# Overlapping the softmax heads of the prompt attention on ScalarE and VectorE, and moving the pool-tail steps inside the projection matmuls

A Trainium2 kernel in raw Bass, reviewed for correctness before it was run.

## The reference

~~~python
import math
import jax
import jax.numpy as jnp
from jax import lax
import numpy as np
D_MODEL = 2048
BATCH = 1
SEQ = 512
DEPTH = 1
DEC_BATCH = 8
DEC_SEQ = 4
PAST_LEN = 4096
PAGE_SIZE = 128
MIX_A = D_MODEL // 2
MIX_B = D_MODEL - MIX_A
GDN_HEADS = 8
GDN_DK = MIX_A // GDN_HEADS
GDN_DV = MIX_A // GDN_HEADS
QK_W = GDN_HEADS * GDN_DK
QKV_W = 2 * QK_W + GDN_HEADS * GDN_DV
CONV_W = 4
CHUNK = 64
POOL_WINDOWS = (2, 4, 8, 16)
POOL_GROUPS = len(POOL_WINDOWS)
POOL_CH = MIX_B // POOL_GROUPS
POOL_BUF = max(POOL_WINDOWS) - 1
N_MEM = 256
X_HEADS = 4
X_HEAD_DIM = D_MODEL // X_HEADS
EPS = 1e-6
COL_ZA = QKV_W
COL_A = COL_ZA + GDN_HEADS * GDN_DV
COL_B = COL_A + GDN_HEADS
COL_U = COL_B + GDN_HEADS
COL_ZB = COL_U + MIX_B
IN_COLS = COL_ZB + MIX_B
kernel_name = "hymba_gdn_pool_memxattn_step"
def rmsnorm(x, g):
    xf = x.astype(jnp.float32)
    y = xf * lax.rsqrt(jnp.mean(xf * xf, axis=-1, keepdims=True) + EPS) * g.astype(jnp.float32)
    return y.astype(x.dtype)
def l2norm(x):
    xf = x.astype(jnp.float32)
    return xf * lax.rsqrt(jnp.sum(xf * xf, axis=-1, keepdims=True) + EPS)
def short_conv(x, buf, w):
    t_len = x.shape[1]
    ext = jnp.concatenate([buf.astype(x.dtype), x], axis=1)
    y = sum(ext[:, j:j + t_len] * w[j] for j in range(CONV_W))
    return jax.nn.silu(y), ext[:, ext.shape[1] - (CONV_W - 1):]
def gated_delta_rule(q, k, v, g, beta, s0, chunk):
    bsz, t_len, n_h, _ = q.shape
    dv = v.shape[-1]
    n_c = t_len // chunk
    def blocks(a):
        a = a.astype(jnp.float32).reshape((bsz, n_c, chunk, n_h) + a.shape[3:])
        return jnp.moveaxis(a, (1, 3), (0, 2))
    qc, kc, vc, bc = blocks(q), blocks(k), blocks(v), blocks(beta)
    gc = jnp.cumsum(blocks(g), axis=-1)
    kb = kc * bc[..., None]
    vb = vc * bc[..., None]
    idx = jnp.arange(chunk)
    incl = idx[:, None] >= idx[None, :]
    strict = idx[:, None] > idx[None, :]
    diff = gc[..., :, None] - gc[..., None, :]
    decay_incl = jnp.exp(jnp.where(incl, diff, -jnp.inf))
    decay_strict = jnp.where(strict, decay_incl, 0.0)
    low = jnp.einsum('nbhik,nbhjk->nbhij', kb, kc) * decay_strict
    eye = jnp.eye(chunk, dtype=jnp.float32)
    t_inv = lax.linalg.triangular_solve(low + eye, jnp.broadcast_to(eye, low.shape),
                                        left_side=True, lower=True, unit_diagonal=True)
    u = jnp.einsum('nbhij,nbhjv->nbhiv', t_inv, vb)
    w = jnp.einsum('nbhij,nbhjk->nbhik', t_inv, kb * jnp.exp(gc)[..., None])
    a_intra = jnp.einsum('nbhik,nbhjk->nbhij', qc, kc) * decay_incl
    def step(s, xs):
        q_, k_, u_, w_, g_, a_ = xs
        v_new = u_ - jnp.einsum('bhck,bhkv->bhcv', w_, s)
        o = (jnp.einsum('bhck,bhkv->bhcv', q_ * jnp.exp(g_)[..., None], s)
             + jnp.einsum('bhij,bhjv->bhiv', a_, v_new))
        g_last = g_[..., -1]
        k_dec = k_ * jnp.exp(g_last[..., None] - g_)[..., None]
        s = s * jnp.exp(g_last)[..., None, None] + jnp.einsum('bhck,bhcv->bhkv', k_dec, v_new)
        return s, o
    s_fin, o = lax.scan(step, s0.astype(jnp.float32), (qc, kc, u, w, gc, a_intra))
    o = jnp.moveaxis(o, (0, 2), (1, 3)).reshape(bsz, t_len, n_h, dv)
    return o, s_fin
def multiscale_pool(u, buf, pos0, pool_w, pool_scale):
    bsz, t_len, c = u.shape
    ext = jnp.concatenate([buf.astype(u.dtype), u], axis=1)
    cs = jnp.cumsum(ext.astype(jnp.float32), axis=1)
    cs = jnp.concatenate([jnp.zeros((bsz, 1, c), jnp.float32), cs], axis=1)
    pos = pos0 + jnp.arange(t_len)
    outs = []
    for gi, win in enumerate(POOL_WINDOWS):
        sl = slice(gi * POOL_CH, (gi + 1) * POOL_CH)
        hi = cs[:, POOL_BUF + 1:POOL_BUF + 1 + t_len, sl]
        lo = cs[:, POOL_BUF + 1 - win:POOL_BUF + 1 - win + t_len, sl]
        cnt = jnp.minimum(win, pos + 1).astype(jnp.float32)[None, :, None]
        d = (hi - lo) / cnt - u[:, :, sl].astype(jnp.float32)
        outs.append(jnp.einsum('btc,cd->btd', d.astype(u.dtype), pool_w[gi]))
    y = jnp.concatenate(outs, axis=-1) * pool_scale
    return y, ext[:, ext.shape[1] - POOL_BUF:]
def memory_kv(mem, norm_mem, w_ck, w_cv):
    bsz, n_mem, _ = mem.shape
    hm = rmsnorm(mem, norm_mem)
    mk = (hm @ w_ck).reshape(bsz, n_mem, X_HEADS, X_HEAD_DIM)
    mv = (hm @ w_cv).reshape(bsz, n_mem, X_HEADS, X_HEAD_DIM)
    return mk, mv
def hybrid_layer(x, mem_k, mem_v, s0, conv_buf, pool_buf, pos0, chunk,
                 norm_mix, w_in, conv_w, a_log, dt_bias, gdn_norm, pool_w, pool_scale, w_out,
                 norm_cross, w_cq, w_co):
    bsz, t_len, _ = x.shape
    h = rmsnorm(x, norm_mix)
    proj = h @ w_in
    qkv, conv_new = short_conv(proj[..., :QKV_W], conv_buf, conv_w)
    q = l2norm(qkv[..., :QK_W].reshape(bsz, t_len, GDN_HEADS, GDN_DK)) * (GDN_DK ** -0.5)
    k = l2norm(qkv[..., QK_W:2 * QK_W].reshape(bsz, t_len, GDN_HEADS, GDN_DK))
    v = qkv[..., 2 * QK_W:].reshape(bsz, t_len, GDN_HEADS, GDN_DV)
    z_a = proj[..., COL_ZA:COL_A].reshape(bsz, t_len, GDN_HEADS, GDN_DV)
    beta = jax.nn.sigmoid(proj[..., COL_B:COL_U].astype(jnp.float32))
    g = -jnp.exp(a_log.astype(jnp.float32)) * jax.nn.softplus(
        proj[..., COL_A:COL_B].astype(jnp.float32) + dt_bias.astype(jnp.float32))
    o, s_new = gated_delta_rule(q, k, v, g, beta, s0, chunk)
    o_a = (rmsnorm(o.astype(x.dtype), gdn_norm) * jax.nn.silu(z_a)).reshape(bsz, t_len, MIX_A)
    pooled, pool_new = multiscale_pool(proj[..., COL_U:COL_ZB], pool_buf, pos0, pool_w, pool_scale)
    o_b = pooled * jax.nn.silu(proj[..., COL_ZB:])
    x = x + jnp.concatenate([o_a, o_b], axis=-1) @ w_out
    h2 = rmsnorm(x, norm_cross)
    qx = (h2 @ w_cq).reshape(bsz, t_len, X_HEADS, X_HEAD_DIM)
    scores = jnp.einsum('bthd,bmhd->bhtm', qx, mem_k).astype(jnp.float32) * (X_HEAD_DIM ** -0.5)
    probs = jax.nn.softmax(scores, axis=-1).astype(x.dtype)
    ctx = jnp.einsum('bhtm,bmhd->bthd', probs, mem_v).reshape(bsz, t_len, D_MODEL)
    x = x + ctx @ w_co
    return x, s_new, conv_new, pool_new
def setup_inputs(seed: int = 0) -> dict:
    key = jax.random.key(seed)
    ks = jax.random.split(key, 26)
    f32 = jnp.float32
    n_l = DEPTH
    def nrm(k, shape, scale):
        return jax.random.normal(k, shape, f32) * scale
    def gain(k, shape):
        return 1.0 + 0.02 * jax.random.normal(k, shape, f32)
    dt = jnp.exp(jax.random.uniform(ks[11], (n_l, GDN_HEADS), f32, math.log(1e-3), math.log(1e-1)))
    dt_bias = dt + jnp.log(-jnp.expm1(-dt))
    a_log = jnp.log(jax.random.uniform(ks[12], (n_l, GDN_HEADS), f32, 1.0, 16.0))
    return {
        "x_prompt": nrm(ks[0], (BATCH, SEQ, D_MODEL), 1.0),
        "x_sample": nrm(ks[1], (DEC_BATCH, DEC_SEQ, D_MODEL), 1.0),
        "mem_prompt": nrm(ks[2], (BATCH, N_MEM, D_MODEL), 1.0),
        "cache_mem_k": nrm(ks[3], (n_l, DEC_BATCH, N_MEM, X_HEADS, X_HEAD_DIM), 1.0),
        "cache_mem_v": nrm(ks[4], (n_l, DEC_BATCH, N_MEM, X_HEADS, X_HEAD_DIM), 1.0),
        "state_delta": nrm(ks[5], (n_l, DEC_BATCH, GDN_HEADS, GDN_DK, GDN_DV), 0.1),
        "state_conv": nrm(ks[6], (n_l, DEC_BATCH, CONV_W - 1, QKV_W), 1.0),
        "state_pool": nrm(ks[7], (n_l, DEC_BATCH, POOL_BUF, MIX_B), 1.0),
        "norm_mix": gain(ks[8], (n_l, D_MODEL)),
        "w_in": nrm(ks[9], (n_l, D_MODEL, IN_COLS), D_MODEL ** -0.5),
        "conv_w": nrm(ks[10], (n_l, CONV_W, QKV_W), CONV_W ** -0.5),
        "a_log": a_log,
        "dt_bias": dt_bias,
        "gdn_norm": gain(ks[13], (n_l, GDN_DV)),
        "pool_w": nrm(ks[14], (n_l, POOL_GROUPS, POOL_CH, POOL_CH), POOL_CH ** -0.5),
        "pool_scale": gain(ks[15], (n_l, MIX_B)),
        "w_out": nrm(ks[16], (n_l, D_MODEL, D_MODEL), D_MODEL ** -0.5),
        "norm_mem": gain(ks[17], (n_l, D_MODEL)),
        "norm_cross": gain(ks[18], (n_l, D_MODEL)),
        "w_cq": nrm(ks[19], (n_l, D_MODEL, D_MODEL), D_MODEL ** -0.5),
        "w_ck": nrm(ks[20], (n_l, D_MODEL, D_MODEL), D_MODEL ** -0.5),
        "w_cv": nrm(ks[21], (n_l, D_MODEL, D_MODEL), D_MODEL ** -0.5),
        "w_co": nrm(ks[22], (n_l, D_MODEL, D_MODEL), D_MODEL ** -0.5),
        "norm_final": gain(ks[23], (D_MODEL,)),
    }
def reference(x_prompt, x_sample, mem_prompt, cache_mem_k, cache_mem_v, state_delta, state_conv,
              state_pool, norm_mix, w_in, conv_w, a_log, dt_bias, gdn_norm, pool_w, pool_scale,
              w_out, norm_mem, norm_cross, w_cq, w_ck, w_cv, w_co, norm_final):
    xp, xs = x_prompt, x_sample
    bp, tp, _ = xp.shape
    ts = xs.shape[1]
    chunk_p = min(CHUNK, tp)
    mk_l, mv_l, dp_l, cp_l, pp_l, ds_l, cs_l, ps_l = [], [], [], [], [], [], [], []
    for l in range(DEPTH):
        lw = dict(norm_mix=norm_mix[l], w_in=w_in[l], conv_w=conv_w[l], a_log=a_log[l],
                  dt_bias=dt_bias[l], gdn_norm=gdn_norm[l], pool_w=pool_w[l],
                  pool_scale=pool_scale[l], w_out=w_out[l], norm_cross=norm_cross[l],
                  w_cq=w_cq[l], w_co=w_co[l])
        mk_p, mv_p = memory_kv(mem_prompt, norm_mem[l], w_ck[l], w_cv[l])
        xp, d_p, c_p, p_p = hybrid_layer(
            xp, mk_p, mv_p,
            jnp.zeros((bp, GDN_HEADS, GDN_DK, GDN_DV), jnp.float32),
            jnp.zeros((bp, CONV_W - 1, QKV_W), xp.dtype),
            jnp.zeros((bp, POOL_BUF, MIX_B), xp.dtype),
            0, chunk_p, **lw)
        xs, d_s, c_s, p_s = hybrid_layer(
            xs, cache_mem_k[l], cache_mem_v[l], state_delta[l], state_conv[l], state_pool[l],
            PAST_LEN, ts, **lw)
        mk_l.append(mk_p); mv_l.append(mv_p); dp_l.append(d_p); cp_l.append(c_p); pp_l.append(p_p)
        ds_l.append(d_s); cs_l.append(c_s); ps_l.append(p_s)
    y_prompt = rmsnorm(xp, norm_final)
    y_sample = rmsnorm(xs, norm_final)
    return (y_prompt, y_sample, jnp.stack(mk_l), jnp.stack(mv_l), jnp.stack(dp_l), jnp.stack(cp_l),
            jnp.stack(pp_l), jnp.stack(ds_l), jnp.stack(cs_l), jnp.stack(ps_l))
_drawn_inputs = setup_inputs
def setup_inputs(seed=0):
    import zlib
    import numpy as np
    out = dict(_drawn_inputs(seed))
    spreads = {}
    factors = {'gdn_norm': 7.543,
     'pool_scale': 8.0,
     'norm_mem': 2.824,
     'norm_cross': 8.0,
     'norm_final': 2.868}
    for name, (base, spread) in spreads.items():
        noise = np.random.default_rng([zlib.crc32(name.encode()), seed]).standard_normal(out[name].shape)
        drawn = base * np.exp(spread * noise) if base else spread * noise
        out[name] = jnp.asarray(drawn.astype(out[name].dtype))
    for name, factor in factors.items():
        out[name] = (out[name] * factor).astype(out[name].dtype)
    return out
~~~

## The kernel before

This version passed the check below.

Parts that the change does not touch are left out, as marked.

~~~python
from contextlib import ExitStack
import numpy as np
import concourse.bass as bass
from concourse import mybir
F32 = mybir.dt.float32
F32R = mybir.dt.float32r
ALU = mybir.AluOpType
ACT = mybir.ActivationFunctionType
AX_X = mybir.AxisListType.X
P = 128
D = 2048
KT = D // P
SEQ = 512
NB, NT = 8, 4
NS = NB * NT
TOK = SEQ + NS
HALF = TOK // 2
HEADS = 8
MEM = 256
XH, XD = 4, 512
DT = XD // P
MIX = 1024
QKV = 3 * MIX
NQKV = QKV // P
COL_A = 4 * MIX
COL_U = COL_A + 2 * HEADS
COL_ZB = COL_U + MIX
WINDOWS = (2, 4, 8, 16)
NG = 4
BUF = 15
EPS = 1e-6
CH = SEQ // P
LEVELS = 7
CSEG = 3 + NT
EXTN = 3 + SEQ + NB * CSEG
YN = EXTN - 3
USEG = BUF + NT
UN = BUF + SEQ + NB * USEG
NTILE = 128
C_ID, C_ONE, C_INCL, C_LEV = 0, 128, 256, 384
C_SINCL = C_LEV + LEVELS * P
C_SL1, C_SL2, C_BM = C_SINCL + 32, C_SINCL + 64, C_SINCL + 96
C_INV = C_BM + NB
C_EPS = C_INV + NG * 16
C_LNQ = C_EPS + 1
NCONST = C_EPS + 2
C_REQ = NCONST
NCONST_ALL = C_REQ + NB * NS
G_MIX, G_MEM, G_CROSS, G_FINAL, G_GDN, G_POOL = 0, 16, 32, 48, 64, 65
NGAIN = 73
NCONV = 4 * NQKV
# ... lines 52 to 77 left out
def build(nc, t):
    with ExitStack() as ctx:
        ARENA, ARENA_END = 16512, 229344
        def sem(name):
            return ctx.enter_context(nc.semaphore(name))
# ... lines 83 to 94 left out
        M_RAW = 0
        M_HIGH = M_RAW + 4 * D
        M_A = M_HIGH + 2 * D
        M_B = M_A + 2 * KT * TOK
        M_C = M_B + KT * TOK
        M_END = (ARENA_END - ARENA) // 32 * 8
# ... lines 101 to 111 left out
        M_W = keep.pos[0]
        M_HIMIX = M_END - KT * TOK
# ... lines 114 to 116 left out
        pj = ctx.enter_context(nc.psum_tensor("pj", [P, 4, 512], F32))
        dk = ctx.enter_context(nc.psum_tensor("dk", [P, 4, 512], F32))
        xT_d = nc.dram_tensor("xT_scratch", [KT, P, TOK], F32, kind="Internal").ap()
        x2T_d = nc.dram_tensor("x2T_scratch", [KT, P, TOK], F32, kind="Internal").ap()
        kT_d = nc.dram_tensor("kT_scratch", [KT, P, MEM], F32, kind="Internal").ap()
        row_d = nc.dram_tensor("row_scratch", [2, HEADS, TOK], F32, kind="Internal").ap()
# ... lines 123 to 133 left out
        STAGES = ("mem", "head", "pool", "out", "cq", "co")
        FIRST = {"mem": 0, "head": 8, "pool": 16, "out": 20, "cq": 24, "co": 28}
        COUNT = {"mem": 8, "head": 8, "pool": 4, "out": 4, "cq": 4, "co": 4}
# ... lines 137 to 166 left out
        def split_low(dve, stage, j, q):
# ... lines 168 to 172 left out
            dve.tensor_tensor(low[q][:], raw[q][:], high[q % 2][:].bitcast(F32), ALU.subtract).then_inc(lo_split, 1)
        def multiply(pe, stage, j, q, xh, xl, n_tok=TOK, steps=None):
            w = 4 * (FIRST[stage] + j) + q
            steps = steps or {}
# ... lines 177 to 227 left out
        def x_scale(dve, n, src, rows):
            xs, o = (xsm, 4) if isinstance(n, int) and n == 1 else (xst, 0)
            dve.wait_ge(rooted, n + 1)
            dve.reciprocal(stat[0:rows, o + 2:o + 3], stat[0:rows, o + 1:o + 2]).then_inc(inverted, 1)
            dve.wait_ge(inverted, n + 1)
            dve.tensor_scalar(xs[0:rows, :], src[0:rows, :], stat[0:rows, o + 2:o + 3], None, ALU.mult).then_inc(x_scaled, 1)
# ... lines 234 to 262 left out
        def sp_mem(sp):
# ... lines 264 to 271 left out
            sp.wait_ge(x_loaded, 16)
            sp.dma_start(xin[1][:], t["mem_prompt"][0, P:MEM, :]).then_inc(x_loaded, 16)
            for q in range(3):
                sp.dma_start(raw[q][:], source("mem", 0, q)).then_inc(w_loaded[q], 16)
# ... lines 276 to 353 left out
        def act_mem(act):
# ... lines 355 to 362 left out
            def group(j, x, keys):
                rows = NS if x == "sample" else P
                for q in range(4):
# ... lines 366 to 373 left out
                    if q == 0 and keys:
                        at_least(act, kts_stored, 16 * j)
                    act.activation(kts[:, q, :], product(q, MEM), ACT.Copy).then_inc(pj_read, 1)
            group(0, "x", True)
            with act.Fori(1, 4) as j:
# ... lines 379 to 451 left out
        SQ = put("sq", [2, TOK], F32, M_W + 3528 + 3 * TOK + 3 * TOK + 2 * TOK + 3 * CH * P)
# ... lines 453 to 472 left out
        S_ = slice(0, NS)
# ... lines 474 to 512 left out
        H_ = slice(0, HEADS)
# ... lines 514 to 564 left out
        ACT_ROWS_BEFORE = {0: 0, 1: 2, 2: 7}
# ... lines 566 to 614 left out
        ROWD_GC = 18
# ... lines 616 to 733 left out
        DVE_CONV, DVE_SPLIT, CONV_C = (1, 4), (2, 5), 1
        LTM_PHASE = {l: 1 if l < 5 else 2 for l in range(1, LEVELS)}
        LEVEL_PHASE = {l: 1 if l < 4 else 2 for l in range(1, LEVELS)}
        def dve_delta(dve, n, q, split, conv):
            if q == 0:
                split()
# ... lines 740 to 755 left out
            if q == 1:
# ... lines 757 to 773 left out
                dve.tensor_tensor(vb, dk[:, 3, :].rearrange("p (c n) -> p c n", c=CH),
                                  hc[:, 1, 0:4].unsqueeze(2).to_broadcast([P, CH, P]), ALU.mult).then_inc(vb_ready, 1)
            for l in range(1, LEVELS):
                if LEVEL_PHASE[l] == q:
# ... lines 778 to 836 left out
        POOL_OLD = (3, 6)
        def pool_delta(pool, n, q, old):
# ... lines 839 to 857 left out
            if q == 3:
# ... lines 859 to 863 left out
                pool.tensor_tensor(vx[S_, :, :], vns[S_, :].unsqueeze(1).to_broadcast([NS, NB, P]),
                                   cst[S_, C_BM:C_BM + NB].unsqueeze(2).to_broadcast([NS, NB, P]), ALU.mult).then_inc(vx_ready, 1)
                pool.wait_ge(rno_ready, n + 1)
                pool.tensor_tensor(rno, rno, zs[:], ALU.mult).then_inc(rz_ready, 1)
# ... lines 868 to 988 left out
        PLACE = [(0, 10), (1, 0), (1, 4), (1, 5)] + [(1, 7), (1, 8), (1, 10), (1, 11), (1, 13), (1, 15),
# ... lines 990 to 997 left out
        def sp_delta(sp, n, q):
            if q == 0:
                at_least(sp, oa_done, n)
                for i, o in enumerate((gcb, betab)):
                    sp.dma_start(o[:], row_d[i, bass.ds(n, 1), :].to_broadcast([P, TOK])).then_inc(row_loaded, 16)
                at_least(sp, s0_stored, 16 * n)
                sp.dma_start(s0[:], t["state_delta"][0, :, bass.ds(n, 1), :, :].rearrange("b o k v -> k (b o) v")).then_inc(s0_loaded, 16)
# ... lines 1005 to 1009 left out
        def loop_heads(eng, body, peel_last=False):
# ... lines 1011 to 1014 left out
            if peel_last:
                body(HEADS - 1)
        def is_first(h):
            return isinstance(h, int) and h == 0
        def sp_heads(sp):
# ... lines 1020 to 1056 left out
        def dve_heads(dve):
            def body(h):
                for q in range(4):
                    def split():
                        split_low(dve, "head", h, q + 1)
                    def conv():
# ... lines 1063 to 1118 left out
        def sp_pool(sp):
            def body(g):
# ... lines 1121 to 1140 left out
                if first:
                    sp_delta_out(sp, HEADS - 1)
            for g in range(NG):
                body(g)
        def sp_ust(sp, g, i):
# ... lines 1146 to 1150 left out
        def act_pool(act):
            def body(g):
                first = is_first(g)
                for q in range(4):
                    if not first:
# ... lines 1156 to 1185 left out
                    act.activation(u_sample(ux)[:, :, 0:BUF],
                                   pj[:, b, HALF:HALF + NB * BUF].rearrange("p (b j) -> p b j", b=NB), ACT.Copy).then_inc(pj_read, 1)
            for g in range(NG):
                body(g)
        def act_ust(act, g, i):
# ... lines 1191 to 1194 left out
        MIX_PARTS = ((0, 4), (4, 8), (8, 14), (14, 16))
# ... lines 1196 to 1204 left out
        def mix_take_low(dve, m):
            a, b = MIX_PARTS[m]
            dve.wait_ge(mix_high, m + 1)
            dve.tensor_tensor(mix_lo[:, a:b, :], mixo[:, a:b, :], mix_hi[:, a:b, :].bitcast(F32), ALU.subtract).then_inc(mix_low, 1)
        def dve_windows(dve, g, i):
            n = 2 * g + i
            dve.wait_ge(pj_read, 4 * (16 + g) + 2 + i + 1)
# ... lines 1212 to 1237 left out
        def dve_pool(dve):
            for g in range(NG):
                for q in range(4):
                    if g > 0:
# ... lines 1242 to 1244 left out
                    if g > 0 and q == 0:
                        dve_windows(dve, g - 1, 1)
                    if g > 0 and q == 1:
                        dve_map(dve, g - 1)
                    if g in (1, 2) and q == 2:
                        mix_take_low(dve, g - 1)
                    if q == 3:
                        dve_windows(dve, g, 0)
        def pool_pool(pool):
            for g in range(NG):
                for q in range(4):
                    if q == 3:
# ... lines 1257 to 1264 left out
                    if q == 0 and g > 0:
                        pool_ucol(pool, g - 1, 1)
            pool_ucol(pool, NG - 1, 1)
        def pool_ucol(pool, g, i):
            pool.wait_ge(pj_read, 4 * (16 + g) + 2 + i + 1)
            at_least(pool, ux_turned, 2 * g + i)
            pool.tensor_copy(ucol[:].rearrange("p (b t) -> p b t", b=NB), u_sample(ux[:])[:, :, BUF:USEG]).then_inc(ucol_ready, 1)
        def pe_ux(g, i):
            def step(pe):
                pe.wait_ge(ucol_ready, 2 * g + i + 1)
                pe.transpose(pj[0:BUF, 2 * i, 0:P], ux[:, SEQ:SEQ + BUF], ident)
                pe.transpose(pj[0:NS, 2 * i, P:2 * P], ucol[:], ident).then_inc(ux_turned, 1)
            return step
        def pe_map(g):
            def step(pe):
                pe.wait_ge(d_tile, 2 * g + 2)
                pe.wait_ge(pw_loaded, 32 * g + 32)
                at_least(pe, ob_done, 2 * g)
                pe.wait_ge(oa_done, HEADS)
                for d in range(2):
                    for b in range(2):
                        for k in range(2):
                            mm = pe.matmul(dk[:, 2 * d + b, 0:HALF], pw[:, k, d, :], dpool[:, k, b * HALF:(b + 1) * HALF],
                                           start=(k == 0), stop=(k == 1))
                mm.then_inc(pooled, 1)
            return step
        def pe_pool(pe):
            def body(g):
                first = is_first(g)
                steps = delta_steps(HEADS - 1) if first else [{}, {}, {}, {}]
                if not first:
                    steps[0][2] = [pe_ux(g - 1, 1)]
                    steps[1][4] = [pe_map(g - 1)]
                steps[3].setdefault(2, []).append(pe_ux(g, 0))
                for q in range(4):
                    w = 4 * (16 + g) + q
                    if first and q == 0:
                        pe.wait_ge(st_ready, 24)
                    if not first:
                        pe.wait_ge(ust_ready, (2 * g - 1, 2 * g, 2 * g, 2 * g)[q])
                    if q >= 2:
                        pe.wait_ge(spool_loaded, 16 * g + 16)
                        pe.wait_ge(pj_read, w - 1)
                        pe.transpose(pj[:, 2 * (q % 2), HALF:HALF + NB * BUF], spool[0:NB * BUF, (q - 2) * P:(q - 1) * P],
                                     ident[0:NB * BUF, 0:NB * BUF]).then_inc(spool_turned, 1)
                    multiply(pe, "pool", g, q, tokens(a_hi), tokens(a_lo), TOK, steps[q])
            body(0)
            with pe.Fori(1, NG) as g:
                body(g)
        take = area(M_W, M_HIMIX)
        xr = [take(f"xr{i}", [TOK]) for i in range(2)]
        x2 = [take(f"x2_{i}", [TOK]) for i in range(2)]
        sqx = take("sqx", [TOK])
        acc = take("acc", [TOK])
        take = area(M_W + 3528, M_HIMIX)
        xr_loaded = [sem(f"xr_loaded{i}") for i in range(2)]
# ... lines 1321 to 1329 left out
        def sp_out(sp):
            def body(j):
                for q in range(4):
                    load_ahead(sp, "out", j, q)
                    if is_first(j) and q == 0:
                        sp_ust(sp, NG - 1, 1)
                        for k in range(2):
                            if k == 0:
                                sp.wait_ge(pooled, NG - 1)
                            sp.dma_start(pw[:, k], t["pool_w"][0, NG - 1, k * P:(k + 1) * P, :].rearrange(
                                "c (d n) -> c d n", d=2)).then_inc(pw_loaded, 16)
                        sp.wait_ge(d_tile, 8)
                        sp.wait_ge(ux_turned, 8)
                    sp_residual(sp, "out", j, q)
                    sp.wait_ge(pj_read, 80 + 4 * j + q) if q or not is_first(j) else None
                    if q:
                        sp_x2(sp, j, q - 1)
                    elif not is_first(j):
                        sp_x2(sp, j - 1, 3)
            body(0)
            body(1)
            body(2)
            body(3)
        def sp_x2(sp, j, q):
            sp.dma_start(x2T_d[4 * j + q, :, :], x2[q % 2][:]).then_inc(x2_stored[q % 2], 16)
        def act_out(act):
            def body(j):
                for q in range(4):
                    cast_high(act, "out", j, q + 1)
                    if is_first(j) and q == 0:
                        act_ust(act, NG - 1, 1)
                        mix_take_high(act, 2)
                        mix_take_high(act, 3)
                    i = 4 * j + q
                    act.wait_ge(pj_read, 80 + i + 1)
                    act.activation(a_hi[:, bass.ds(i, 1), :].rearrange("p o n -> p (o n)"), x2[q % 2][:], ACT.Copy,
                                   scale=gain[:, bass.ds(G_CROSS + i, 1)]).then_inc(h_high, 1)
                    at_least(act, acc_done, i)
                    act.activation(sqx[:], x2[q % 2][:], ACT.Square).then_inc(sqx_ready, 1)
            body(0)
            with act.Fori(1, 4) as j:
                body(j)
        def dve_out(dve):
            def body(j):
                for q in range(4):
                    split_low(dve, "out", j, q + 1)
                    if is_first(j) and q == 0:
                        dve_windows(dve, NG - 1, 1)
                        dve_map(dve, NG - 1)
                        mix_take_low(dve, 2)
                        mix_take_low(dve, 3)
                    i = 4 * j + q
                    dve.wait_ge(tile_done, 80 + i + 1)
                    dve.wait_ge(xr_loaded[q % 2], 32 * j + 16 * (q // 2) + 16)
                    at_least(dve, x2_stored[q % 2], 32 * j + 16 * (q // 2))
                    at_least(dve, sqx_ready, i - 1)
                    at_least(dve, h_low, i - 1)
                    dve.tensor_tensor(halves(x2[q % 2][:]), product(q), halves(xr[q % 2][:]), ALU.add).then_inc(pj_read, 1)
                    dve.wait_ge(h_high, i + 1)
                    dve.scalar_tensor_tensor(a_lo[:, bass.ds(i, 1), :].rearrange("p o n -> p (o n)"), x2[q % 2][:],
                                             gain[:, bass.ds(G_CROSS + i, 1)],
                                             a_hi[:, bass.ds(i, 1), :].rearrange("p o n -> p (o n)").bitcast(F32),
                                             ALU.mult, ALU.subtract).then_inc(h_low, 1)
            body(0)
            with dve.Fori(1, 4) as j:
                body(j)
        def pool_sum(pool, r0):
            if r0 == 0:
                pool.wait_ge(pooled, NG)
                pool.memset(acc[:], 0.0).then_inc(acc_zero, 1)
            else:
                pool.wait_ge(sv_done.sem, sv_done.at(32))
                pool.memset(acc[:], 0.0).then_inc(acc_zero, 1)
            pool.wait_ge(acc_zero, 1 if r0 == 0 else 2)
            def body(i):
                pool.wait_ge(sqx_ready, r0 + i + 1)
                at_least(pool, acc_done, r0 + i)
                pool.tensor_tensor(acc[:], acc[:], sqx[:], ALU.add).then_inc(acc_done, 1)
            body(0)
            with pool.Fori(1, 16) as i:
                body(i)
        def pe_out(pe):
            def split(m):
                return lambda pe: pe.wait_ge(mix_low, m)
            pe.wait_ge(ust_ready, 7)
            pe.wait_ge(mix_low, 2)
            for q in range(4):
                steps = {}
                if q == 0:
                    steps = {0: [pe_ux(NG - 1, 1)], 2: [pe_map(NG - 1)], 7: [split(3)], 13: [split(4)]}
                if q == 1:
                    pe.wait_ge(ust_ready, 8)
                multiply(pe, "out", 0, q, tokens(mix_hi), tokens(mix_lo), TOK, steps)
            with pe.Fori(1, 4) as j:
                for q in range(4):
                    multiply(pe, "out", j, q, tokens(mix_hi), tokens(mix_lo))
        qx = put("qx", [KT, TOK], F32, M_B)
        col2 = put("col2", [16], F32, M_END - 64)
        rsb = put("rsb", [NS], F32, M_END - 48)
        own = put("own", [NB, NS], F32, M_END - 64 - NB * NS)
        req = put("req", [NB, NS], F32, M_END - 64 - 2 * NB * NS)
        own_loaded = Reused(vec_loaded, 16 * 8)
        sums_done, col2_root, col2_inv, col2_ready, qs_scaled = (sem(n) for n in (
            "sums_done", "col2_root", "col2_inv", "col2_ready", "qs_scaled"))
        def sp_cq(sp):
            def body(j):
                for q in range(4):
                    load_ahead(sp, "cq", j, q)
                    if is_first(j) and q == 0:
                        sp.wait_ge(pj_read, 96)
                        sp_x2(sp, 3, 3)
                        sp.wait_ge(tile_done, 96)
                        sp.dma_start(own[:], t["consts"][:, C_REQ:C_REQ + NB * NS].rearrange("p (b n) -> p b n", b=NB)).then_inc(
                            own_loaded.sem, 16)
# ... lines 1444 to 1447 left out
        def act_cq(act):
            def body(j):
                for q in range(4):
                    cast_high(act, "cq", j, q + 1)
                    if is_first(j) and q == 1:
                        act.wait_ge(sums_done, 1)
                        act.activation(col2[:, 0:4], dk[:, 0, 0:4], ACT.Sqrt, scale=1.0 / D, bias=eps_col)
# ... lines 1455 to 1461 left out
        def dve_cq(dve):
            def body(j):
                for q in range(4):
                    split_low(dve, "cq", j, q + 1)
                    if is_first(j) and q == 1:
                        dve.wait_ge(col2_root, 1)
                        dve.reciprocal(col2[:, 0:4], col2[:, 0:4])
                        dve.reciprocal(rsb[:], rsb[:]).then_inc(col2_inv, 1)
                        dve.wait_ge(col2_inv, 1)
                        dve.tensor_scalar(col2[:, 0:4], col2[:, 0:4], XD ** -0.5, None, ALU.mult)
                        dve.tensor_scalar(rsb[:], rsb[:], XD ** -0.5, None, ALU.mult).then_inc(col2_ready, 1)
                        dve.wait_ge(own_loaded.sem, own_loaded.at(16))
                        dve.wait_ge(col2_ready, 1)
                        dve.tensor_tensor(req[:], own[:], rsb[:].unsqueeze(1).to_broadcast([P, NB, NS]),
                                          ALU.mult).then_inc(qs_scaled, 1)
            body(0)
# ... lines 1478 to 1499 left out
        kc = [take(f"kc{i}", [2, XD]) for i in range(4)]
        kct = [take(f"kct{i}", [DT, MEM]) for i in range(2)]
        ktb = [take(f"ktb{i}", [DT, MEM]) for i in range(2)]
        vtb = take("vtb", [2, XD])
        prb = take("prb", [4, MEM])
        ptb = take("ptb", [2, SEQ])
        prt = take("prt", [2, XH, NS])
        m8 = take("m8", [16])
        prs = put("prs", [XH, MEM], F32, M_A + KT * TOK + 12 * TOK)
        qmb = [put(f"qmb{i}", [KT, NS], F32, M_A + i * KT * NS) for i in range(2)]
        pmb = [put(f"pmb{i}", [2, XH, NS], F32, M_W + 4 * 2 * XD + i * 2 * XH * NS) for i in range(2)]
        svr = put("svr", [XH, XD], F32, M_W + 4 * 2 * XD + 2 * DT * MEM)
        m4 = put("m4", [16], F32, M_END - 16)
        kc_loaded = [sem(f"kc_loaded{i}") for i in range(4)]
# ... lines 1514 to 1517 left out
        svr_turned = Reused(kk_done, HEADS)
        prs_turned = Reused(v_turned, HEADS)
        sv_done = Reused(tu_done, (LEVELS - 1) * HEADS)
        sc_done = Reused(ks_done, 3 * HEADS)
# ... lines 1522 to 1527 left out
        svr_v = sem("svr_v")
        exp_s = Reused(ln_done, HEADS)
        prt_ready = Reused(rn_done, HEADS)
        sv_high = Reused(d_exp, HEADS)
        exp_p = Reused(eg_ready, HEADS)
# ... lines 1533 to 1535 left out
        nmax_s = Reused(d_ready, HEADS)
        prs_ready = Reused(kq_normed, HEADS)
        ctx_low_s = Reused(qg_ready, HEADS)
        mx_done = Reused(at_ready, HEADS)
# ... lines 1540 to 1543 left out
        rcp_p = Reused(vn_ready, 4 * HEADS)
        rcp_s = Reused(hc_ready, HEADS)
        mm_s = Reused(us_ready, (LEVELS - 6) * HEADS)
        def is_last(i):
# ... lines 1548 to 1550 left out
        def sp_attention(sp):
# ... lines 1552 to 1556 left out
            def keys(b):
                for h in range(XH):
                    if not is_first(b):
                        sp.wait_ge(kc_turned.sem, kc_turned.at(4 * b + h - 3))
                    sp.dma_start(kc[h][:], cache(t["cache_mem_k"], b, h)).then_inc(kc_loaded[h], 16)
            def values(b):
                for h in range(XH):
                    if is_first(b):
                        sp.wait_ge(kc_turned.sem, kc_turned.at(29 + h))
                    else:
# ... lines 1567 to 1571 left out
            values(0)
            for h in range(1, XH):
                if h + 1 < XH:
                    sp.wait_ge(sc_done.sem, sc_done.at(h))
                    sp_ktb(sp, h + 1)
# ... lines 1577 to 1584 left out
        def pe_sample_keys(pe):
# ... lines 1586 to 1595 left out
            def scores(b, h, par, first, last):
# ... lines 1597 to 1601 left out
                for d in range(DT):
                    mm = pe.matmul(pj[S_, h, 0:MEM], qmb[par][:, DT * h + d, :], kct[h % 2][:, d, :],
                                   start=(first and d == 0), stop=(last and d == DT - 1))
                mm.then_inc(sk_done.sem, 1)
            pe.wait_ge(pj_read, 112)
            pe.wait_ge(col2_root, 1)
            def body(i):
                for par in range(2):
                    b = 2 * i + par
                    turn(b, 0)
                    for h in range(XH):
                        if h + 1 < XH:
                            turn(b, h + 1)
                        scores(b, h, par, is_first(i) and par == 0, is_last(i) and par == 1)
            body(0)
            with pe.Fori(1, NB // 2 - 1) as i:
                body(i)
            body(NB // 2 - 1)
        def queries(dve, b, par):
            at_least(dve, sk_done, 4 * (b - 1))
            dve.tensor_tensor(qmb[par][:], qx[:, :, SEQ:TOK], req[:, bass.ds(b, 1), :].to_broadcast([P, KT, NS]),
                              ALU.mult).then_inc(qm_ready.sem, 1)
        def probabilities(dve, b, par):
            at_least(dve, sv_done, 4 * (b - 1))
            dve.tensor_tensor(pmb[par][:].rearrange("p m h n -> p (m h) n"), prt[:].rearrange("p m h n -> p (m h) n"),
                              own[:, bass.ds(b, 1), :].to_broadcast([P, 2 * XH, NS]), ALU.mult).then_inc(pm_ready.sem, 1)
        def take_keys(eng, b, mine):
            for h in range(XH):
                u = 4 * b + h
                eng.wait_ge(kc_turned.sem, kc_turned.at(u + 1))
# ... lines 1632 to 1639 left out
        def pe_attention(pe):
            pe_sample_keys(pe)
            def scores(h):
# ... lines 1643 to 1647 left out
                if h == 1:
                    pe.wait_ge(exp_s.sem, exp_s.at(1))
                for i in range(4):
                    for d in range(DT):
# ... lines 1652 to 1654 left out
            def turn(h):
                pe.wait_ge(prb_ready.sem, prb_ready.at(h + 1))
                if h == 0:
                    pe.wait_ge(prt_ready.sem, prt_ready.at(1))
                at_least(pe, ptb_a, h)
                at_least(pe, ptb_v, h)
# ... lines 1661 to 1674 left out
            scores(1)
            pe.wait_ge(prs_ready.sem, prs_ready.at(1))
            for m in range(2):
                for h in range(XH):
                    mm = pe.transpose(dk[:, 2, (m * XH + h) * NS:(m * XH + h + 1) * NS], prs[S_, h, m * P:(m + 1) * P], ident[S_, S_])
            mm.then_inc(prs_turned.sem, 1)
            for h in range(XH):
                turn(h)
                if h + 2 < XH:
                    scores(h + 2)
                context(h)
            def values(i):
                for par in range(2):
                    b = 2 * i + par
                    pe.wait_ge(pm_ready.sem, pm_ready.at(b + 1))
                    for h in range(XH):
                        pe.wait_ge(kc_loaded[h], 16 * (NB + 1) + 16 * b)
                        for m in range(2):
                            mm = pe.matmul(pj[S_, h, :], pmb[par][:, m, h, :], kc[h][:, m, :],
                                           start=(is_first(i) and par == 0 and m == 0), stop=(is_last(i) and par == 1 and m == 1))
                        mm.then_inc(sv_done.sem, 1)
            pe.wait_ge(cx_low.sem, cx_low.at(16))
            pe.wait_ge(exp_p.sem, exp_p.at(4))
            values(0)
            with pe.Fori(1, NB // 2 - 1) as i:
                values(i)
            values(NB // 2 - 1)
            pe.wait_ge(svr_a.sem, svr_a.at(1))
            pe.wait_ge(svr_v, 1)
            for k in range(KT):
                mm = pe.transpose(dk[:, 0, k * NS:(k + 1) * NS], svr[S_, k // DT, (k % DT) * P:(k % DT + 1) * P], ident[S_, S_])
            mm.then_inc(svr_turned.sem, 1)
        def act_attention(act):
            act.wait_ge(tile_done, 96)
            def body(i):
                for par in range(2):
                    take_keys(act, 2 * i + par, 0)
            body(0)
            with act.Fori(1, NB // 2) as i:
                body(i)
            act.wait_ge(nmax_s.sem, nmax_s.at(1))
            for h in range(XH):
                a = act.activation(prs[S_, h, :], pj[S_, h, 0:MEM], ACT.Exp, bias=m8[S_, 4 + h:5 + h],
                                   accum_out=m8[S_, 8 + h:9 + h])
            a.then_inc(exp_s.sem, 1)
            for h in range(XH):
                act.wait_ge(nmax.sem, nmax.at(h + 1))
                at_least(act, p_turned, h)
                for i in range(4):
                    a = act.activation(prb[:, i, :], scp(h)[:, i // 2, (i % 2) * 256:(i % 2) * 256 + 256], ACT.Exp,
                                       scale=col2[:, i:i + 1], bias=m4[:, 4 + i:5 + i], accum_out=m4[:, 8 + i:9 + i])
                a.then_inc(exp_p.sem, 1)
                if h == 0:
                    act.wait_ge(prs_turned.sem, prs_turned.at(1))
                    act.activation(prt[:].rearrange("p m h n -> p (m h n)"), dk[:, 2, 0:MEM], ACT.Copy).then_inc(prt_ready.sem, 1)
                act.wait_ge(p_turned.sem, p_turned.at(h + 1))
                at_least(act, cx_done, 4 * h)
                act.activation(ptb[:, 0, :], dk[:, 2, :], ACT.Copy).then_inc(ptb_a.sem, 1)
                for d in range(DT):
                    act.wait_ge(cx_done.sem, cx_done.at(4 * h + d + 1))
                    act.activation(a_hi[:, DT * h + d, 0:SEQ], pj[:, 2 + d % 2, :], ACT.Copy).then_inc(cx_high.sem, 1)
            act.wait_ge(sv_done.sem, sv_done.at(32))
            act.activation(svr[S_, 0:2, :], pj[S_, 0:2, :], ACT.Copy).then_inc(svr_a.sem, 1)
            act.wait_ge(svr_turned.sem, svr_turned.at(1))
            act.activation(a_hi[:, :, SEQ:TOK], dk[:, 0, :].rearrange("p (k n) -> p k n", k=KT), ACT.Copy).then_inc(sv_high.sem, 1)
        def dve_attention(dve):
            dve.wait_ge(tile_done, 96)
            queries(dve, 0, 0)
            def body(i):
                for par in range(2):
                    b = 2 * i + par
                    if not (is_first(i) and par == 0):
                        queries(dve, b, par)
                    take_keys(dve, b, 1)
            body(0)
            with dve.Fori(1, NB // 2) as i:
                body(i)
            dve.wait_ge(sk_done.sem, sk_done.at(32))
            dve.tensor_reduce(m8[S_, 0:4], pj[S_, :, 0:MEM], AX_X, ALU.max).then_inc(mm_s.sem, 1)
            dve.wait_ge(mm_s.sem, mm_s.at(1))
            dve.tensor_scalar(m8[S_, 4:8], m8[S_, 0:4], -1.0, None, ALU.mult).then_inc(nmax_s.sem, 1)
            for h in range(XH):
                dve.wait_ge(sc_done.sem, sc_done.at(h + 1))
                dve.tensor_reduce(m4[:, 0:4], scp(h)[:, 0:2, :].rearrange("p b (i m) -> p (b i) m", i=2), AX_X, ALU.max).then_inc(mx_done.sem, 1)
                dve.wait_ge(mx_done.sem, mx_done.at(h + 1))
                at_least(dve, exp_p, h)
                dve.scalar_tensor_tensor(m4[:, 4:8], m4[:, 0:4], -1.0, col2[:, 0:4], ALU.mult, ALU.mult).then_inc(nmax.sem, 1)
                if h == 0:
                    dve.wait_ge(exp_s.sem, exp_s.at(1))
                    dve.reciprocal(m8[S_, 0:4], m8[S_, 8:12]).then_inc(rcp_s.sem, 1)
                    dve.wait_ge(rcp_s.sem, rcp_s.at(1))
                    dve.tensor_tensor(prs[S_, :, :], prs[S_, :, :], m8[S_, 0:4].unsqueeze(2).to_broadcast([NS, XH, MEM]),
                                      ALU.mult).then_inc(prs_ready.sem, 1)
                dve.wait_ge(exp_p.sem, exp_p.at(h + 1))
                dve.reciprocal(m4[:, 0:4], m4[:, 8:12]).then_inc(rcp_p.sem, 1)
                dve.wait_ge(rcp_p.sem, rcp_p.at(h + 1))
                dve.tensor_tensor(prb[:], prb[:], m4[:, 0:4].unsqueeze(2).to_broadcast([P, 4, MEM]), ALU.mult).then_inc(prb_ready.sem, 1)
                dve.wait_ge(p_turned.sem, p_turned.at(h + 1))
                at_least(dve, cx_done, 4 * h)
                dve.tensor_copy(ptb[:, 1, :], dk[:, 3, :]).then_inc(ptb_v.sem, 1)
                for d in range(DT):
                    dve.wait_ge(cx_high.sem, cx_high.at(4 * h + d + 1))
                    dve.tensor_tensor(a_lo[:, DT * h + d, 0:SEQ], pj[:, 2 + d % 2, :], a_hi[:, DT * h + d, 0:SEQ].bitcast(F32),
                                      ALU.subtract).then_inc(cx_low.sem, 1)
            dve.wait_ge(prt_ready.sem, prt_ready.at(1))
            probabilities(dve, 0, 0)
            probabilities(dve, 1, 1)
            with dve.Fori(1, NB // 2) as i:
                for par in range(2):
                    probabilities(dve, 2 * i + par, par)
            dve.wait_ge(sv_done.sem, sv_done.at(32))
            dve.tensor_copy(svr[S_, 2:4, :], pj[S_, 2:4, :]).then_inc(svr_v, 1)
            dve.wait_ge(sv_high.sem, sv_high.at(1))
            dve.tensor_tensor(a_lo[:, :, SEQ:TOK], dk[:, 0, :].rearrange("p (k n) -> p k n", k=KT),
                              a_hi[:, :, SEQ:TOK].bitcast(F32), ALU.subtract).then_inc(ctx_low_s.sem, 1)
        xg = put("xg", [KT, TOK], F32, M_B)
        take = area(M_W + 6 * TOK + 64, M_END - 64)
        yb = [take(f"yb{i}", [D]) for i in range(2)]
        rs3 = take("rs3", [8])
        y_stored = [sem(f"y_stored{i}") for i in range(2)]
        (xg_ready, root3, rs3_ready, y_turned, y_act, y_dve) = (sem(n) for n in (
            "xg_ready", "root3", "rs3_ready", "y_turned", "y_act", "y_dve"))
        def sp_co(sp):
            def body(j):
                for q in range(4):
                    load_ahead(sp, "co", j, q)
                    if is_first(j) and q == 0:
                        for i in range(2):
                            sp.wait_ge(x2_stored[i], 128)
# ... lines 1804 to 1845 left out
        def dve_co(dve):
# ... lines 1847 to 1859 left out
            dve.wait_ge(root3, 1)
            dve.reciprocal(rs3[:, 0:4], rs3[:, 0:4])
            dve.reciprocal(rs3[S_, 4:5], rs3[S_, 4:5]).then_inc(rs3_ready, 1)
            dve.wait_ge(rs3_ready, 1)
            for n in range(5):
# ... lines 1865 to 1930 left out
INPUTS = ("x_prompt", "x_sample", "mem_prompt", "cache_mem_k", "cache_mem_v", "state_delta", "state_conv", "state_pool",
          "norm_mix", "w_in", "conv_w", "a_log", "dt_bias", "gdn_norm", "pool_w", "pool_scale", "w_out", "norm_mem",
          "norm_cross", "w_cq", "w_ck", "w_cv", "w_co", "norm_final")
OUTPUTS = (("y_prompt", (1, SEQ, D)), ("y_sample", (NB, NT, D)),
           ("mem_k_prompt", (1, 1, MEM, XH, XD)), ("mem_v_prompt", (1, 1, MEM, XH, XD)),
           ("delta_prompt", (1, 1, HEADS, P, P)), ("conv_prompt", (1, 1, 3, QKV)), ("pool_prompt", (1, 1, BUF, MIX)),
           ("delta_sample", (1, NB, HEADS, P, P)), ("conv_sample", (1, NB, 3, QKV)), ("pool_sample", (1, NB, BUF, MIX)))
def kernel(**inputs):
# ... lines 1939 to 1945 left out
    for name in INPUTS + ("consts",):
        a = arrays[f"in_{name}_dram"]
        t[name] = nc.dram_tensor(f"in_{name}_dram", a.shape, mybir.dt.from_np(a.dtype), kind="ExternalInput").ap()
    for i, (name, shape) in enumerate(OUTPUTS):
        t[name] = nc.dram_tensor(f"out_{i}_dram", shape, F32, kind="ExternalOutput").ap()
# ... lines 1951 to 1954 left out
~~~

## The change

The prompt attention is software-pipelined. VectorE takes the maxima of head h+1 ahead of its wait for head h's transposes, ScalarE takes its exponentials as soon as head h's probabilities have been transposed, and the division by the sums is placed between head h's context evacuations, so TensorE finds the next probabilities ready. In the pool and output stages, the transposes of `ux` for i = 1, and in the output stage the pool-map matmuls, run at later k-steps of the surrounding projection. The last window sum on VectorE goes ahead of the weight split, so TensorE waits less for both.

~~~diff
--- before.py
+++ after.py
@@ -1292,9 +1292,9 @@
             def body(g):
                 first = is_first(g)
                 steps = delta_steps(HEADS - 1) if first else [{}, {}, {}, {}]
                 if not first:
-                    steps[0][2] = [pe_ux(g - 1, 1)]
+                    steps[0][5] = [pe_ux(g - 1, 1)]
                     steps[1][4] = [pe_map(g - 1)]
                 steps[3].setdefault(2, []).append(pe_ux(g, 0))
                 for q in range(4):
                     w = 4 * (16 + g) + q
@@ -1371,11 +1371,12 @@
                 body(j)
         def dve_out(dve):
             def body(j):
                 for q in range(4):
+                    if is_first(j) and q == 0:
+                        dve_windows(dve, NG - 1, 1)
                     split_low(dve, "out", j, q + 1)
                     if is_first(j) and q == 0:
-                        dve_windows(dve, NG - 1, 1)
                         dve_map(dve, NG - 1)
                         mix_take_low(dve, 2)
                         mix_take_low(dve, 3)
                     i = 4 * j + q
@@ -1415,9 +1416,9 @@
             pe.wait_ge(mix_low, 2)
             for q in range(4):
                 steps = {}
                 if q == 0:
-                    steps = {0: [pe_ux(NG - 1, 1)], 2: [pe_map(NG - 1)], 7: [split(3)], 13: [split(4)]}
+                    steps = {1: [pe_ux(NG - 1, 1)], 6: [pe_map(NG - 1)], 7: [split(3)], 13: [split(4)]}
                 if q == 1:
                     pe.wait_ge(ust_ready, 8)
                 multiply(pe, "out", 0, q, tokens(mix_hi), tokens(mix_lo), TOK, steps)
             with pe.Fori(1, 4) as j:
@@ -1716,21 +1717,24 @@
             for h in range(XH):
                 a = act.activation(prs[S_, h, :], pj[S_, h, 0:MEM], ACT.Exp, bias=m8[S_, 4 + h:5 + h],
                                    accum_out=m8[S_, 8 + h:9 + h])
             a.then_inc(exp_s.sem, 1)
-            for h in range(XH):
+            def exps(h):
                 act.wait_ge(nmax.sem, nmax.at(h + 1))
                 at_least(act, p_turned, h)
                 for i in range(4):
                     a = act.activation(prb[:, i, :], scp(h)[:, i // 2, (i % 2) * 256:(i % 2) * 256 + 256], ACT.Exp,
                                        scale=col2[:, i:i + 1], bias=m4[:, 4 + i:5 + i], accum_out=m4[:, 8 + i:9 + i])
                 a.then_inc(exp_p.sem, 1)
-                if h == 0:
-                    act.wait_ge(prs_turned.sem, prs_turned.at(1))
-                    act.activation(prt[:].rearrange("p m h n -> p (m h n)"), dk[:, 2, 0:MEM], ACT.Copy).then_inc(prt_ready.sem, 1)
+            exps(0)
+            act.wait_ge(prs_turned.sem, prs_turned.at(1))
+            act.activation(prt[:].rearrange("p m h n -> p (m h n)"), dk[:, 2, 0:MEM], ACT.Copy).then_inc(prt_ready.sem, 1)
+            for h in range(XH):
                 act.wait_ge(p_turned.sem, p_turned.at(h + 1))
                 at_least(act, cx_done, 4 * h)
                 act.activation(ptb[:, 0, :], dk[:, 2, :], ACT.Copy).then_inc(ptb_a.sem, 1)
+                if h + 1 < XH:
+                    exps(h + 1)
                 for d in range(DT):
                     act.wait_ge(cx_done.sem, cx_done.at(4 * h + d + 1))
                     act.activation(a_hi[:, DT * h + d, 0:SEQ], pj[:, 2 + d % 2, :], ACT.Copy).then_inc(cx_high.sem, 1)
             act.wait_ge(sv_done.sem, sv_done.at(32))
@@ -1752,28 +1756,35 @@
             dve.wait_ge(sk_done.sem, sk_done.at(32))
             dve.tensor_reduce(m8[S_, 0:4], pj[S_, :, 0:MEM], AX_X, ALU.max).then_inc(mm_s.sem, 1)
             dve.wait_ge(mm_s.sem, mm_s.at(1))
             dve.tensor_scalar(m8[S_, 4:8], m8[S_, 0:4], -1.0, None, ALU.mult).then_inc(nmax_s.sem, 1)
-            for h in range(XH):
+            def maxima(h):
                 dve.wait_ge(sc_done.sem, sc_done.at(h + 1))
                 dve.tensor_reduce(m4[:, 0:4], scp(h)[:, 0:2, :].rearrange("p b (i m) -> p (b i) m", i=2), AX_X, ALU.max).then_inc(mx_done.sem, 1)
                 dve.wait_ge(mx_done.sem, mx_done.at(h + 1))
                 at_least(dve, exp_p, h)
                 dve.scalar_tensor_tensor(m4[:, 4:8], m4[:, 0:4], -1.0, col2[:, 0:4], ALU.mult, ALU.mult).then_inc(nmax.sem, 1)
-                if h == 0:
-                    dve.wait_ge(exp_s.sem, exp_s.at(1))
-                    dve.reciprocal(m8[S_, 0:4], m8[S_, 8:12]).then_inc(rcp_s.sem, 1)
-                    dve.wait_ge(rcp_s.sem, rcp_s.at(1))
-                    dve.tensor_tensor(prs[S_, :, :], prs[S_, :, :], m8[S_, 0:4].unsqueeze(2).to_broadcast([NS, XH, MEM]),
-                                      ALU.mult).then_inc(prs_ready.sem, 1)
+            def over_sums(h):
                 dve.wait_ge(exp_p.sem, exp_p.at(h + 1))
                 dve.reciprocal(m4[:, 0:4], m4[:, 8:12]).then_inc(rcp_p.sem, 1)
                 dve.wait_ge(rcp_p.sem, rcp_p.at(h + 1))
                 dve.tensor_tensor(prb[:], prb[:], m4[:, 0:4].unsqueeze(2).to_broadcast([P, 4, MEM]), ALU.mult).then_inc(prb_ready.sem, 1)
+            maxima(0)
+            dve.wait_ge(exp_s.sem, exp_s.at(1))
+            dve.reciprocal(m8[S_, 0:4], m8[S_, 8:12]).then_inc(rcp_s.sem, 1)
+            dve.wait_ge(rcp_s.sem, rcp_s.at(1))
+            dve.tensor_tensor(prs[S_, :, :], prs[S_, :, :], m8[S_, 0:4].unsqueeze(2).to_broadcast([NS, XH, MEM]),
+                              ALU.mult).then_inc(prs_ready.sem, 1)
+            over_sums(0)
+            for h in range(XH):
+                if h + 1 < XH:
+                    maxima(h + 1)
                 dve.wait_ge(p_turned.sem, p_turned.at(h + 1))
                 at_least(dve, cx_done, 4 * h)
                 dve.tensor_copy(ptb[:, 1, :], dk[:, 3, :]).then_inc(ptb_v.sem, 1)
                 for d in range(DT):
+                    if d == 2 and h + 1 < XH:
+                        over_sums(h + 1)
                     dve.wait_ge(cx_high.sem, cx_high.at(4 * h + d + 1))
                     dve.tensor_tensor(a_lo[:, DT * h + d, 0:SEQ], pj[:, 2 + d % 2, :], a_hi[:, DT * h + d, 0:SEQ].bitcast(F32),
                                       ALU.subtract).then_inc(cx_low.sem, 1)
             dve.wait_ge(prt_ready.sem, prt_ready.at(1))
~~~

## The check

The check is the build for the chip, then a run in the instruction-level simulator with its race detector on. The run must end, and the outputs must be finite and agree with the reference within bounds. The ways it can end:

A. it passes
B. a data race: two accesses to the same memory (SBUF, PSUM or DRAM) that nothing orders, a PSUM bank conflict among them
C. a semaphore race: a wait that different increments can meet, or an increment or clear that is not ordered with a wait and can change what the wait sees
D. deadlock or hang: instructions wait on each other for ever, whether the build finds the cycle, the simulator stops, or the run times out
E. NaN or inf turns up in an output or on the way
F. wrong values: finite, but they differ from the reference by more than the check allows
G. a read of memory that was never written or still holds another tile's data, or an access out of bounds
H. the build refuses the kernel: no space, an operand or instruction that the hardware rules do not allow, or a check of the builder such as low-precision accumulation
I. the chip stops the program with an error

## The review, before the run

**Head pipeline, order of events.** TensorE runs scores(0), scores(1), the `prs` transposes, then per head turn(h), scores(h+2), context(h).
- VectorE: maxima(1) needs `sc_done` 2, which TensorE gives before turn(0).
- ScalarE: exps(1) needs `nmax` 2 and `p_turned` 1, and both come without context(0).
- over_sums(1) sits at d == 2 and needs `exp_p` 2. ScalarE gives that before its first `cx_high`.
- turn(1) needs `prb_ready` 2, `ptb_a` 1 and `ptb_v` 1.
- For h = 1 and 2 the same holds with counts one higher. Each semaphore gets as many increments as before. No cycle found.

**`prb`.** exps(h+1) overwrites it after `at_least(act, p_turned, h)`, called with h+1, so head h has been transposed. Safe.

**Score banks.** scores(h+2) follows turn(h), which waits `prb_ready` h+1. That is after exps(h) and maxima(h). The context uses pj banks 2 and 3, and the transposes use dk banks 2 and 3. Safe as far as `scp` can be inferred.

**`m4[:, 8:12]`.** The reciprocal of head h leads through `prb_ready`, turn and `p_turned` h+1 to exps(h+1). Safe.

**`m4[:, 4:8]`.** maxima(h+1) writes it after `exp_p` h+1. Safe.

**`m4[:, 0:4]`.** This is the least trustworthy place. over_sums(h) ends with `dve.tensor_tensor(prb[:], prb[:], m4[:, 0:4]...)`, which reads these columns and increments `prb_ready`. The next writer is `dve.tensor_reduce(m4[:, 0:4], scp(h)...)` of maxima(h+1).

Before the change, VectorE waited for `p_turned` h+1 between the two. That follows `prb_ready` h+1, so the read had completed.

Now maxima(1) comes straight after over_sums(0). Its only wait before the write is `sc_done` 2, from scores(1), which TensorE issued before turn(0) and which says nothing about `prb_ready` 1. The `exp_p` wait comes after the write and was already met.

For maxima(2), the multiply of over_sums(1) is followed only by waits for `cx_high` 3 and 4 and `sc_done` 3. All of these come from scores(2) and context(0), before turn(1) consumes `prb_ready` 2. maxima(3) has the same shape.

So a VectorE read and a later VectorE write of the same bytes have program order and no semaphore between them.

The values should survive, since the engine streams in order. The question is whether the detector accepts program order. The Trainium skill's VectorE page says the drain between VectorE operations is not a data-visibility fence, though what it measures is read-after-write.

This kernel guards exactly this kind of pair elsewhere. In `dve_out`, `at_least(dve, h_low, i - 1)` makes VectorE wait for its own read of `x2[q % 2]` from two tiles earlier before writing it again. That wait has no other purpose. `mx_done` and `rcp_p` are self-waits for read-after-write. The missing counterpart here is a wait for `prb_ready` h before the reduce.

**pe_ux at step 5 in the pool stage.** It writes pj bank 2 during q = 0, whose product appears to use banks 0 and 1. q = 1 still waits `ust_ready` 2g. Safe.

**pe_out steps 1, 6, 7, 13.** The `ux` transposes still precede the map, and the map precedes `split(3)` and `split(4)`. The chain from `pooled` through dve_map and mix_take_high to `mix_low` 4 is unbroken. Safe.

**dve_windows ahead of split_low.** It waits `pj_read` 80, which needs only the finished pool stage. `split_low` prepares q = 1, so TensorE's q = 0 does not need it. The hidden waits inside dve_windows are the residual doubt.

**Numerics, shapes, initialisation.** The operations and operands are the same; only their order changes.

Chances: A 38, B 54, C 2, D 3, E 0.5, F 1, G 0.5, H 0.5, I 0.5.
Forecast: B.

## The result

The version failed with a data race.

~~~text
RaceCondition: Single-core race (core 0)
WRITE(m4_161) without proper synchronization with prior op READ(m4_161) which is DVE instruction #1012, but this WRITE is only synchronized with DVE instructions through #1011.
Prior Instruction I-4201 : DVE TensorTensor wait:S[vn_ready]>=33 out=[dt.float32@prb_151_set:[[1024, 128], [1, 1024]]] in=[dt.float32@prb_151_set:[[1024, 128], [1, 1024]], dt.float32@m4_161_set:[[16, 128], [1, 4], [0, 256]]] op=AluOpType.mult  update:S[kd_ready]++1
Current Instruction I-4203 : DVE TensorReduce wait:S[ks_done]>=26 out=[dt.float32@m4_161_set:[[16, 128], [1, 4]]] in=[dt.float32@pj_set:[[2048, 128], [256, 4], [1, 256]]] op=AluOpType.max axis=AxisListType.X  update:S[at_ready]++1
~~~

## The repair

A later version passed the same check. Against the failing version:

~~~diff
--- before.py
+++ after.py
@@ -1753,22 +1753,22 @@
             body(0)
             with dve.Fori(1, NB // 2) as i:
                 body(i)
             dve.wait_ge(sk_done.sem, sk_done.at(32))
             dve.tensor_reduce(m8[S_, 0:4], pj[S_, :, 0:MEM], AX_X, ALU.max).then_inc(mm_s.sem, 1)
             dve.wait_ge(mm_s.sem, mm_s.at(1))
             dve.tensor_scalar(m8[S_, 4:8], m8[S_, 0:4], -1.0, None, ALU.mult).then_inc(nmax_s.sem, 1)
             def maxima(h):
                 dve.wait_ge(sc_done.sem, sc_done.at(h + 1))
-                dve.tensor_reduce(m4[:, 0:4], scp(h)[:, 0:2, :].rearrange("p b (i m) -> p (b i) m", i=2), AX_X, ALU.max).then_inc(mx_done.sem, 1)
+                dve.tensor_reduce(m4[:, 12:16], scp(h)[:, 0:2, :].rearrange("p b (i m) -> p (b i) m", i=2), AX_X, ALU.max).then_inc(mx_done.sem, 1)
                 dve.wait_ge(mx_done.sem, mx_done.at(h + 1))
                 at_least(dve, exp_p, h)
-                dve.scalar_tensor_tensor(m4[:, 4:8], m4[:, 0:4], -1.0, col2[:, 0:4], ALU.mult, ALU.mult).then_inc(nmax.sem, 1)
+                dve.scalar_tensor_tensor(m4[:, 4:8], m4[:, 12:16], -1.0, col2[:, 0:4], ALU.mult, ALU.mult).then_inc(nmax.sem, 1)
             def over_sums(h):
                 dve.wait_ge(exp_p.sem, exp_p.at(h + 1))
                 dve.reciprocal(m4[:, 0:4], m4[:, 8:12]).then_inc(rcp_p.sem, 1)
                 dve.wait_ge(rcp_p.sem, rcp_p.at(h + 1))
                 dve.tensor_tensor(prb[:], prb[:], m4[:, 0:4].unsqueeze(2).to_broadcast([P, 4, MEM]), ALU.mult).then_inc(prb_ready.sem, 1)
             maxima(0)
             dve.wait_ge(exp_s.sem, exp_s.at(1))
             dve.reciprocal(m8[S_, 0:4], m8[S_, 8:12]).then_inc(rcp_s.sem, 1)
             dve.wait_ge(rcp_s.sem, rcp_s.at(1))
~~~

## Why

**The fault.** `m4[:, 0:4]` held two things: the maxima written by `dve.tensor_reduce(m4[:, 0:4], scp(h)...)` and the reciprocals written by `dve.reciprocal(m4[:, 0:4], m4[:, 8:12])`. The reciprocals are read by the multiply `dve.tensor_tensor(prb[:], prb[:], m4[:, 0:4]...)`. After the change, the next head's reduce can overwrite the columns without waiting for that multiply to complete.

**Reading the message.** `rcp_p` is `Reused(vn_ready, 4 * HEADS)`, an offset of 32. The prior instruction's `S[vn_ready]>=33` is therefore `rcp_p.at(1)`, the multiply of `over_sums(0)`. `sc_done` is `Reused(ks_done, 3 * HEADS)`, an offset of 24. The current instruction's `S[ks_done]>=26` is therefore `sc_done.at(2)`, the reduce of `maxima(1)`. The semaphore `at_ready` that it increments matches `mx_done`.

**Order of events on VectorE.**
1. `over_sums(0)` issues the reciprocal and waits for `rcp_p.at(1)`, so the reciprocal has completed.
2. It issues the multiply, which is DVE instruction #1012. It increments `prb_ready` when it completes.
3. `maxima(1)` waits for `sc_done.at(2)` and issues the reduce into `m4[:, 0:4]`.

TensorE gives the second `sc_done` in `scores(1)`, ahead of `turn(0)`. `turn(0)` is what consumes the first `prb_ready`, so the wait in step 3 proves nothing about the multiply. The wait `at_least(dve, exp_p, h)` comes after the reduce and was already met in `over_sums(0)`. That agrees with "only synchronized with DVE instructions through #1011". That #1011 is the reciprocal is an inference from its place in the code.

Before the change, VectorE waited for `p_turned.at(h + 1)` between the multiply of head h and the reduce of head h+1. TensorE reaches that count only after `prb_ready` h+1, so the wait ordered the pair. The new loop calls `maxima(h + 1)` ahead of that wait.

By reading, `maxima(2)` and `maxima(3)` have the same gap: the waits for `cx_high` and `sc_done` before them need TensorE work that comes before `turn(1)` and `turn(2)`, and ScalarE's copies of it, none of which waits for the multiply in question. The run stopped at the first pair, so these were not run.

**The repair.** Both changed lines are needed. The reduce now writes `m4[:, 12:16]`, and the `scalar_tensor_tensor` reads the maxima from there. The tile has 16 columns, so the slice is in bounds. The reported pair no longer shares bytes, so the repair removes the hazard itself and does not just silence the check.

Both column groups are ordered when they are used again:
- Columns 12 to 15: the read in `maxima(h)` leads through `nmax` and `exps(h)` to `exp_p` h+1. `over_sums(h)` waits for that before `maxima(h+1)` writes.
- Columns 0 to 3: the multiply of head h leads through `prb_ready` and `p_turned` h+1, which VectorE waits for before the reciprocal of `over_sums(h+1)`.

A wait for `prb_ready` h at the head of `maxima(h)`, for h above 0, should also order the pair. It would hold VectorE until its multiply is done; not run.

**Unrelated parts.** The new step positions in `pe_pool` and `pe_out`, the earlier `dve_windows`, and the ScalarE side (`exps`) are unchanged in the version that passed.

**Not settled.** The run stopped at the race, so whether the failing version's values were right was not run.

## On a chip

Nothing shown settles whether the chip would be harmed. The Trainium skill's VectorE page measures stale data for a read after a write on the same engine without a semaphore, whereas this is a write after a read. The code has the multiply streaming its inputs ahead of a reduce that must stream 256 scores per partition before it has its first maximum, so harm looks unlikely, but that is reasoning and was not run.

## The review in hindsight

The forecast and the cause were both right, down to the pair of instructions. The deciding step asked, for each column group of `m4`, which wait stands between the last reader and the next writer. It found that maxima(1)'s "only wait before the write is `sc_done` 2", which "says nothing about `prb_ready` 1". Comparing this with the old order, where the `p_turned` wait stood in between, showed that the move had removed the ordering.

The review left open "whether the detector accepts program order". The tool's message shows that it does not.

The other places called safe are the same in the version that passed. The fix the review implied, a wait for `prb_ready`, differs from the one made, which gives the maxima their own columns; the wait was not run.

## What to carry to other kernels

When a loop is software-pipelined, list every small scratch slice that two steps share, and find the wait between its last read and its next write in the new order. A wait kept for another purpose, here `p_turned`, may also have been ordering that pair. In this run the race detector did not take VectorE's program order as ordering a read and a later write of the same bytes. Separate columns remove such a pair without adding a wait, but the next reuse of each slice must still be checked.
